# A change to a kernel

A Trainium2 kernel in raw Bass. Each change is traced through the code before it is run; then its result is given, and at the end why.

## The inputs

From the reference program:

~~~python
D_MODEL = 1024
BATCH = 1
SEQ = 256
DEPTH = 2
N_MEM = 256
HEAD_DIM = 64
SWA_HEADS = 8
SWA_KV_HEADS = 2
SWA_GROUP = SWA_HEADS // SWA_KV_HEADS
WINDOW = 128
SB_HEADS = 8
SB_BLOCK = 128
HGRN_HEAD_DIM = 128
HGRN_HEADS = D_MODEL // HGRN_HEAD_DIM
HGRN_CHUNK = 32
XA_HEADS = 4
XA_HEAD_DIM = D_MODEL // XA_HEADS
D_FF = 128 * ((8 * D_MODEL // 3 + 127) // 128)
CONV_WIDTH = 3
ROPE_THETA = 10000.0
EPS = 1e-6
N_EVEN = (DEPTH + 1) // 2
N_ODD = DEPTH // 2
SWA_Q_W = SWA_HEADS * HEAD_DIM
SWA_KV_W = SWA_KV_HEADS * HEAD_DIM
SB_W = SB_HEADS * HEAD_DIM
AB_IN = SWA_Q_W + 2 * SWA_KV_W + 3 * SB_W
AB_OUT = SWA_Q_W + SB_W
N_MIXERS = 2
POOL_WINDOWS = (2, 4, 8, 16)
POOL_GROUPS = len(POOL_WINDOWS)
POOL_GROUP_DIM = D_MODEL // POOL_GROUPS
N_HEADS = 16
N_KV_GROUPS = 4
HEADS_PER_GROUP = N_HEADS // N_KV_GROUPS
HEAD_DIM_2 = D_MODEL // N_HEADS
Q_DIM = N_HEADS * HEAD_DIM_2
KV_DIM = N_KV_GROUPS * HEAD_DIM_2
N_BRANCHES = 3
CMP_STRIDE = 16
CMP_BLOCK = 2 * CMP_STRIDE
def setup_inputs(seed=0):
    out = dict(first_inputs(seed))
    for name, value in second_inputs(seed + 1).items():
        if name != "x":
            out[name + "_2"] = value
    return out
def setup_inputs(seed=0):
    import zlib
    import numpy as np
    out = dict(_drawn_inputs(seed))
    spreads = {}
    factors = {'norm_cross': 8.0,
     'norm_mem': 5.31,
     'swa_q_norm': 5.954,
     'swa_k_norm': 7.579,
     'hgrn_o_norm': 3.441,
     'xa_q_norm': 8.0,
     'xa_k_norm': 7.681,
     'nsa_pe_k_2': 23.017,
     'nsa_pe_v_2': 3.737,
     'swa_sinks': 8.0}
    for name, (base, spread) in spreads.items():
        noise = np.random.default_rng([zlib.crc32(name.encode()), seed]).standard_normal(out[name].shape)
        drawn = base * np.exp(spread * noise) if base else spread * noise
        out[name] = __import__('jax').numpy.asarray(drawn.astype(out[name].dtype))
    for name, factor in factors.items():
        out[name] = (out[name] * factor).astype(out[name].dtype)
    return out
~~~

## The kernel

This version passes the check below. Parts that the changes do not touch are left out, as marked.

~~~python
from contextlib import ExitStack
import concourse.bass as bass
import numpy as np
from concourse import mybir
F32 = mybir.dt.float32
F32R = mybir.dt.float32r
I32 = mybir.dt.int32
U32 = mybir.dt.uint32
ALU = mybir.AluOpType
ACT = mybir.ActivationFunctionType
AX = mybir.AxisListType.X
P = 128
T = 256
D = 1024
NB = D // P
BLK = T
SLOT = 16 * P
QUARTERS = 4
BANKS = 3
RAWS = 6
DEPTH = 4
# ... lines 22 to 24 left out
HALF = MOE_FF // 2
ALPHA = 4.0 ** 0.25
NCMP = 15
MASKED = -1.0e30
HG_LEVELS = 7
ROUND = 1.5 * 2.0 ** 23
_C1 = 6.28125
_C2 = round((2.0 * np.pi - _C1) * 2.0 ** 20) / 2.0 ** 20
TWO_PI = (_C1, _C2, 2.0 * np.pi - _C1 - _C2)
PI = 3.1415925
# ... lines 35 to 41 left out
    for layer in range(2):
# ... lines 43 to 49 left out
    for part in range(2):
# ... lines 51 to 63 left out
FIRST = SLOTS - 8 * PER_EXPERT
AHEAD = 3
STREAM = SLOTS + DEPTH
CONST = {}
# ... lines 68 to 75 left out
PARAM = {}
# ... lines 77 to 81 left out
    PARAM[_name] = (_at, _n)
    _at += _n
N_PARAM = _at
def build(nc, stream, x_in, mem_in, pos_in, params, consts, stage_consts, w1_in, out):
    ctx = ExitStack()
    with ctx:
# ... lines 88 to 90 left out
        def sb(name, cols, dt=F32):
            at = used[0]
# ... lines 93 to 96 left out
        def over(name, first, cols, dt=F32, skip=0):
            return nc.alloc_sbuf_tensor_at(name, [P, cols], dt, offset=placed[first] + skip * 4)
        def sem(name):
            return ctx.enter_context(nc.semaphore(name))
        raw = [sb(f"raw{i}", SLOT) for i in range(RAWS)]
# ... lines 102 to 104 left out
        hh = sb("hh", NB * BLK, F32R)
        hl = sb("hl", NB * BLK, F32R)
        ahi = sb("ahi", HALF * BLK, F32R)
        alo = sb("alo", HALF * BLK, F32R)
        hf = sb("hf", NB * BLK)
        rstd = sb("rstd", BLK)
        const = sb("const", N_CONST)
        par = sb("par", N_PARAM)
        stage = sb("stage", 1024)
        zero = sb("zero", P, F32R)
        small = sb("small", 640)
# ... lines 116 to 119 left out
        hg_values = over("hg_values", "ahi", 2048)
# ... lines 121 to 124 left out
        ident_r = over("ident_r", "const", P, F32R)
        rope_tmp = over("rope_tmp", "alo", 4 * BLK)
        sb_z = over("sb_z", "alo", 3072)
        ps = ctx.enter_context(nc.psum_tensor("ps", [P, 8, 512], F32))
        assert used[0] <= nc.sbuf_base, (used[0], nc.sbuf_base)
        def C(name, a=0, n=None):
            at, size = CONST[name]
            return const[:, at + a:at + (size if n is None else a + n)]
        def R(name, a=0, n=1):
            return par[:, PARAM[name][0] + a:PARAM[name][0] + a + n]
        def W(block, n=1):
            return work[:, block * BLK:(block + n) * BLK]
        def Wc(col, n):
            return work[:, col:col + n]
        def xb(b, n=1):
            return x[:, b * BLK:(b + n) * BLK]
        def banks(b, n=2):
            return ps[:, b:b + n, :].rearrange("p b c -> p (b c)")
        def r3(ap, b):
            return ap.rearrange("p (b c) -> p b c", b=b)
        raw_loaded = [sem(f"raw_loaded{i}") for i in range(RAWS)]
        hi_ready = sem("hi_ready")
        lo_ready = [sem(f"lo_ready{i}") for i in range(RAWS)]
        slot_used = sem("slot_used")
        banks_drained = sem("banks_drained")
# ... lines 150 to 152 left out
        acc_drained = sem("acc_drained")
        dve_step = sem("dve_step")
        act_step = sem("act_step")
# ... lines 156 to 161 stand in the diff
        w1_loaded = sem("w1_loaded")
# ... lines 163 to 168 stand in the diff
        rstd_ready = sem("rstd_ready")
        mean_ready = sem("mean_ready")
        norm_scaled = sem("norm_scaled")
        hi_done = sem("hi_done")
        ln_centred = sem("ln_centred")
        x_ready = sem("x_ready")
        h_ready = sem("h_ready")
# ... lines 176 to 209 left out
        d_ready = sem("d_ready")
# ... lines 211 to 216 stand in the diff
        hg_turned = sem("hg_turned")
        hg_kept = sem("hg_kept")
# ... lines 219 to 309 left out
        CMP_LANE = 66
        CMP_COLS = (20 * BLK, 24 * BLK)
# ... lines 312 to 316 left out
        HG_OUT = [W((2 * s + 8) if s < 4 else (2 * s - 8 if s < 8 else 2 * s), 2) for s in range(16)]
        SCORE_BANK = (0, 6)
        ident = ident_r[:, :].bitcast(F32)
# ... lines 320 to 327 left out
            return 2 + 2 * (u % 2)
# ... lines 329 to 334 stand in the diff
        def xa_bank(pair):
# ... lines 336 to 369 left out
        def wait_lo(eng, g, e=0):
            eng.wait_ge(lo_ready[g % RAWS], e * (PER_EXPERT // RAWS) + (g // RAWS + 1))
        def few_flag(eng):
            eng.wait_ge(few_ready, 1)
# ... lines 374 to 384 stand in the diff
                sp.dma_start(raw[g % RAWS][:, :], stream[source]).then_inc(raw_loaded[g % RAWS], 16)
            def expert_slot(g):
                part, s = divmod(g - FIRST, HALF + HALF // 2)
                return (g - s % 2, s % 2) if s < HALF else (g, None)
            for g in range(RAWS, FIRST):
                load(g, source_of(g))
            with sp.Fori(0, EXPERTS) as e:
                for g in range(FIRST, FIRST + PER_EXPERT):
                    sp.wait_ge(slot_used, e * PER_EXPERT + (g + 1 - RAWS))
                    at, half = expert_slot(g)
                    to = raw[g % RAWS]
                    if half is None:
                        sp.dma_start(to[:, :], stream[e * PER_EXPERT + at]).then_inc(raw_loaded[g % RAWS], 16)
# ... lines 398 to 408 left out
        def _(pool):
            def split_lo(g, e=0, odd=0):
                pool.wait_ge(hi_ready, e * PER_EXPERT + (g + 1))
                nc.gpsimd.tensor_tensor(wlo[g % RAWS][:, :], raw[g % RAWS][:, :], whi[hi_at(g, odd)][:, :].bitcast(F32),
                                        ALU.subtract).then_inc(lo_ready[g % RAWS], 1)
# ... lines 414 to 426 left out
        def _(act):
            chain = [0]
            def link(ins):
                chain[0] += 1
                ins.then_inc(act_step, 1)
                act.wait_ge(act_step, chain[0])
            def split_hi(g, e=0, odd=0):
                act.wait_ge(raw_loaded[g % RAWS], e * (16 * PER_EXPERT // RAWS) + 16 * (g // RAWS + 1))
                if g >= DEPTH:
                    act.wait_ge(slot_used, e * PER_EXPERT + (g - DEPTH + 1))
                nc.scalar.activation(whi[hi_at(g, odd)][:, :], raw[g % RAWS][:, :], ACT.Copy).then_inc(hi_ready, 1)
            def split_phase(name, then=None):
                ph = PHASES[name]
                for s in range(ph.n):
                    split_hi(ph.g + s + DEPTH)
                    if then is not None and s in then:
                        then[s]()
            def load_log_exp():
                act.preload_act_table_set("natural_log_exp_and_others")
            def norm_act(n, count, eps):
                act.wait_ge(sums_ready, n + 1)
                link(nc.scalar.activation(rstd[:, :], ps[:, 7, 0:BLK], ACT.Ln, scale=1.0 / count, bias=eps_ap(eps)))
                nc.scalar.activation(rstd[:, :], rstd[:, :], ACT.Exp, scale=-0.5).then_inc(rstd_ready, 1)
            def round_quarter(c, src):
                nc.scalar.activation(hh[:, c * 512:(c + 1) * 512], src[:, c * 512:(c + 1) * 512], ACT.Copy).then_inc(hi_done, 1)
# ... lines 452 to 459 stand in the diff
                    act.wait_ge(ln_centred, QUARTERS * i + c + 1)
                    nc.scalar.activation(hf[:, c * 512:(c + 1) * 512], x[:, c * 512:(c + 1) * 512], ACT.Square).then_inc(squares_ready, 1)
# ... lines 462 to 468 stand in the diff
                    if c and not last:
                        act.wait_ge(x_ready, QUARTERS * i + c)
                        round_quarter(c - 1, x)
            def eps_ap(eps):
                return C("eps6") if eps == 1e-6 else C("eps5")
# ... lines 474 to 485 left out
            def softmax_act(kind, u0, between=None):
# ... lines 487 to 491 left out
                for step in range(len(us) + 2):
                    if step < len(us):
                        exponentials(kind, u0 + step, P * key_tiles(kind, us[step][1]), SCORE_BANK[(u0 + step) % 2])
                    if step >= 2:
# ... lines 496 to 499 left out
                        nc.scalar.activation(r3(PT[u % 2], 4)[:, :, 0:nk], r3(banks(2), 4)[:, :, 0:nk], ACT.Copy).then_inc(pt_copied, 1)
                    if between is not None and step in between:
# ... lines 502 to 512 stand in the diff
                            gate = Wc(512 * ((ph.g + s) % BANKS), BLK)
                            act.wait_ge(banks_drained, ph.e + s + 1)
                            nc.scalar.activation(gate, gate, ACT.Silu).then_inc(gate_act, 1)
                        else:
                            silu_gate(ph, s)
                        split_hi(ph.g + s + DEPTH)
                    if i == 2:
                        load_log_exp()
            def silu_gate(ph, s):
# ... lines 522 to 524 left out
                nc.scalar.activation(Wc(512 * bank, BLK), ps[:, bank, 0:BLK], ACT.Silu).then_inc(gate_act, 1)
            def xa_act(layer, before):
# ... lines 527 to 549 left out
                for s in range(12):
# ... lines 551 to 566 left out
                    if s == 9:
# ... lines 568 to 570 left out
                        load_log_exp()
                    if s == 10:
                        keep_values(1)
                keep_values(2)
# ... lines 575 to 592 stand in the diff
                nc.scalar.activation(SB_T[u], SB_T[u], ACT.Exp, scale=-1.0).then_inc(sb_exp, 1)
            softmax_act("swa", SWA_U, {u - 1: lambda u=u: sb_small(u) for u in range(4)})
# ... lines 595 to 597 left out
            for u in range(4):
                act.wait_ge(d_ready, u + 1)
                at_least(act, sb_pv_done, u - 1)
# ... lines 601 to 612 stand in the diff
            def gates_of_f():
                act.wait_ge(banks_drained, hg.e + 4)
                nc.scalar.activation(W(32, 8), W(8, 8), ACT.Sigmoid, scale=-1.0)
                nc.scalar.activation(W(8, 8), W(8, 8), ACT.Sigmoid).then_inc(hg_sig, 1)
            def log_decays():
# ... lines 618 to 620 left out
                for h in range(8):
                    ins = nc.scalar.activation(HG_D[0][:, h * BLK:(h + 1) * BLK], W(8 + h), ACT.Ln,
                                               scale=small[:, 440 + h:441 + h], bias=small[:, 432 + h:433 + h])
# ... lines 624 to 626 left out
            def decay_factors(k):
# ... lines 628 to 631 left out
                    nc.scalar.activation(hg_tiles(d)[:, :, 1, :], hg_tiles(W(8, 8))[:, :, 1, :], ACT.Exp).then_inc(hg_e, 1)
# ... lines 633 to 643 stand in the diff
                    log_decays()
                if s == 9:
                    act.wait_ge(hg_s, 3)
                    nc.scalar.activation(HG_A[:, :, 1, :], r3(banks(4), 8), ACT.Copy).then_inc(hg_a, 1)
                if 6 <= s <= 13 and s != 8:
                    decay_factors(s - 4 if s < 8 else s - 5)
# ... lines 650 to 656 stand in the diff
            def out_squares(c):
                act.wait_ge(hg_o, c + 1)
                nc.scalar.activation(hf[:, c * 512:(c + 1) * 512], ps[:, c, :], ACT.Square).then_inc(hg_osq, 1)
            def out_log(c):
                act.wait_ge(hg_osum, c + 1)
                nc.scalar.activation(W(8 + 2 * c, 2), ps[:, 4 + c, :], ACT.Ln, scale=1.0 / 128, bias=C("eps6")).then_inc(hg_ln, 1)
            def out_rstd(c):
# ... lines 664 to 670 stand in the diff
            out_log(0)
# ... lines 672 to 785 left out
        def _(pe):
# ... lines 787 to 791 left out
            def keep_warm(bank, n):
                for _ in range(n):
                    mm(ps[:, bank, 0:BLK], zero[:, :], zero[:, :].unsqueeze(1).to_broadcast([P, 2, P]), start=True, stop=True)
# ... lines 795 to 814 left out
            def proj_pe(name, h, then=None, idle=0, norm=None):
                ph = PHASES[name]
                for s in range(ph.n):
                    proj_slot(ph, s, h=h, idle=0 if s else idle, norm=None if s else norm)
                    if then is not None and s in then:
                        then[s]()
# ... lines 821 to 856 left out
            def norm_pe(n):
                sums_pe(hf, 7, lambda c: pe.wait_ge(squares_ready, QUARTERS * n + c + 1)).then_inc(sums_ready, 1)
# ... lines 859 to 881 left out
            def softmax_pe(kind, u0, o0, q_at, k_at, v_at, cmp=None, between=None):
                us = units(kind)
                branches = 2 if kind == "nsa" else 1
                for step in range(len(us) + 3):
                    if step < len(us):
# ... lines 887 to 898 left out
                        for h in range(4):
                            at = place(kind, h)
# ... lines 901 to 917 left out
                    if step >= 3:
# ... lines 919 to 932 left out
                        for h in range(4):
                            at = 2 * place(kind, h)
# ... lines 935 to 939 left out
            def xa_pe(layer, h):
# ... lines 941 to 1009 left out
                products(0)
# ... lines 1011 to 1019 stand in the diff
                    last = mm(ps[:, 3 + b // 2, (b % 2) * 256:(b % 2 + 1) * 256], C("ones64"), W(18 + b), start=True, stop=True)
                last.then_inc(head_sums, 1)
            def swa_half_turns():
                pe.wait_ge(rope_in, 1)
                for b in range(5):
                    last = mm(ps[:, 3 + b // 2, (b % 2) * 256:(b % 2 + 1) * 256], C("rot"), W(b), start=True, stop=True)
                last.then_inc(rope_rot, 1)
            def swa_key_copies():
                pe.wait_ge(heads_ready, 1)
# ... lines 1029 to 1035 stand in the diff
                for b in range(4):
                    last = turn(ps[:, 5 + tt, b * P:(b + 1) * P], W(14 + b)[:, tt * P:(tt + 1) * P])
            last.then_inc(v_turned, 1)
# ... lines 1039 to 1044 stand in the diff
                    rows = slice(64 * h, 64 * h + 64)
                    for kt in range(2):
# ... lines 1047 to 1069 left out
            for u in range(4):
# ... lines 1071 to 1074 left out
                for h in range(2):
                    for kt in range(2):
                        last = mm(ps[64 * h:64 * h + 64, 4 + 2 * (o % 2), 0:256], Wc(9728 + kt * 512 + (2 * u + h) * 64, 64),
                                  PT[u % 2][:, h * 512 + kt * 256:h * 512 + (kt + 1) * 256], start=(kt == 0), stop=(kt == 1))
                last.then_inc(sb_pv_done, 1)
            proj_pe("ab_out", 2, {1: lambda: norm_pe(1)})
# ... lines 1081 to 1088 stand in the diff
                for tt in range(2):
# ... lines 1090 to 1092 left out
            def hg_scores(k):
                lv, d = HG_ROUNDS[k], HG_D[k % 3]
                pairs = [(0, 1)] if lv == 0 else [(0, 0), (1, 1)]
                if k == 0:
                    pe.wait_ge(hg_kf, 1)
                    pe.wait_ge(banks_drained, hg.e + 8)
# ... lines 1099 to 1108 left out
                last.then_inc(hg_s, 1)
            def after_hg_slot(s):
# ... lines 1111 to 1117 stand in the diff
            pe.wait_ge(hg_a, len(HG_ROUNDS) - 1)
            pe.wait_ge(hg_kept, 4)
            A = lambda h, n: Wc(10240 + h * 384 + n * P, P)
            V = lambda h, t: hg_values[:, t * 1024 + h * P:t * 1024 + (h + 1) * P]
# ... lines 1122 to 1185 left out
            def hidden_layers():
# ... lines 1187 to 1189 left out
                for br in range(2):
                    for j in range(16):
                        at = CMP_COLS[br] + j % 8 * CMP_LANE + j // 8
# ... lines 1193 to 1204 left out
            def compressed_scores():
# ... lines 1206 to 1208 left out
                for qt in range(2):
                    for h in range(16):
                        g, rows = h // 4, slice(64 * (h % 2), 64 * (h % 2) + 64)
                        at = (qt * 8 + h // 2 % 2 * 4 + g) * NCMP
# ... lines 1213 to 1300 left out
            def few_gu(gu, s, e, q):
# ... lines 1302 to 1306 left out
                for c in range(NB // 2):
                    n = e % 2 * NB + s % 2 * 4 + c
                    at = slice(n * P, (n + 1) * P)
# ... lines 1310 to 1422 left out
        def _(dve):
            chain, order = [0], [dve_step]
            V = nc.vector
            def step(ins):
                chain[0] = chain[0] + 1
                ins.then_inc(order[0], 1)
            def sync():
                dve.wait_ge(order[0], chain[0])
            def link(ins):
                step(ins)
                sync()
            def split_lo(g, e=0, odd=0):
                dve.wait_ge(hi_ready, e * PER_EXPERT + (g + 1))
                V.tensor_tensor(wlo[g % RAWS][:, :], raw[g % RAWS][:, :], whi[hi_at(g, odd)][:, :].bitcast(F32),
                                ALU.subtract).then_inc(lo_ready[g % RAWS], 1)
# ... lines 1438 to 1448 stand in the diff
            def proj_add(name, alpha=1.0, square=False, then=None):
                ph = PHASES[name]
                for s in range(ph.n):
                    split_lo(ph.g + s + AHEAD)
                    drain(ph, s, lambda bank, s: V.scalar_tensor_tensor(
                        out=xs(s), in0=xs(s), scalar=alpha, in1=ps[:, bank, :], op0=ALU.mult, op1=ALU.add))
                    if square:
                        dve.wait_ge(banks_drained, ph.e + s + 1)
# ... lines 1457 to 1459 left out
                dve.wait_ge(banks_drained, ph.e + ph.n)
# ... lines 1461 to 1466 left out
            def all_squares(src):
                for c in range(QUARTERS):
                    squares(src, c)
# ... lines 1470 to 1479 left out
            def to_hi(src):
                return lambda c: step(V.tensor_copy(q4(hh, c), q4(src, c)))
            def to_lo(src):
                return lambda c: V.tensor_tensor(q4(hl, c), q4(src, c), q4(hh, c).bitcast(F32), ALU.subtract).then_inc(h_ready, 1)
            def split_h(src):
# ... lines 1485 to 1490 stand in the diff
                    if c < QUARTERS:
                        for b in (2 * c, 2 * c + 1):
                            ins = V.scalar_tensor_tensor(out=hf[:, b * BLK:(b + 1) * BLK], in0=src[:, b * BLK:(b + 1) * BLK],
                                                         scalar=R(gain, at + b), in1=rstd[:, :], op0=ALU.mult, op1=ALU.mult)
                        ins.then_inc(norm_scaled, 1)
                    if c:
                        dve.wait_ge(hi_done, QUARTERS * HI_AT[n] + c)
                        low_quarter(c - 1, hf)
# ... lines 1499 to 1527 left out
            def normalise(kind, u, g, qt, br):
# ... lines 1529 to 1533 left out
                if kind == "nsa":
                    at = 64 + qt * 48 + g * 12
# ... lines 1536 to 1560 left out
            def evacuate(o, blocks, col, bank, width=P):
                b0, n = blocks
                view = lambda t: t[:, :].rearrange("p (b c) -> p b c", b=NB)[:, b0:b0 + n, col:col + width]
# ... lines 1564 to 1570 stand in the diff
                    if ph.kind == "down":
                        for s in range(ph.n):
                            split_lo(ph.g + s + AHEAD)
                        continue
                    first = 0 if i == 0 else HALF
                    for s in range(ph.n):
# ... lines 1577 to 1580 left out
                        if conv:
# ... lines 1582 to 1597 left out
                            ins.then_inc(banks_drained, 1)
                            split_lo(ph.g + s + AHEAD)
                            dve.wait_ge(banks_drained, ph.e + s + 1)
                            dve.wait_ge(gate_act, ph.a + s + 1)
                            link(V.tensor_tensor(f, buf[:, 0:BLK], buf[:, BLK:2 * BLK], ALU.mult))
                        else:
                            split_lo(ph.g + s + AHEAD)
                            dve.wait_ge(gate_act, ph.a + s + 1)
                            V.tensor_tensor(f, buf[:, 0:BLK], ps[:, bank, BLK:2 * BLK], ALU.mult).then_inc(banks_drained, 1)
                            dve.wait_ge(banks_drained, ph.e + s + 1)
                        split_act(s, f)
                for c in range(QUARTERS):
                    if c < QUARTERS - 1:
# ... lines 1611 to 1618 stand in the diff
                link(V.tensor_copy(ahi[:, at], f))
                V.tensor_tensor(alo[:, at], f, ahi[:, at].bitcast(F32), ALU.subtract).then_inc(act_ready, 1)
            def xa(layer, before):
                mem, kv, u0 = W(24, 8), PHASES[f"kv{layer}"], XA_U[layer]
                out = PHASES[before]
                def mem_halves():
                    mem_to_hi = lambda c: step(V.tensor_copy(alo[:, c * 512:(c + 1) * 512], q4(mem, c)))
                    lo_at = lambda c: alo[:, 2048 + c * 512:2560 + c * 512] if c < 3 else ahi[:, 2048:2560]
                    mem_to_lo = lambda c: V.tensor_tensor(lo_at(c), q4(mem, c), alo[:, c * 512:(c + 1) * 512].bitcast(F32),
                                                          ALU.subtract).then_inc(h_ready, 1)
# ... lines 1629 to 1652 left out
                def keep(s):
                    at = 2 * s if s < 4 else (16 + 2 * (s - 4) if s < 8 else 8 + 2 * (s - 8))
                    drain(kv, s, lambda bank, s: V.tensor_copy(W(at, 2), ps[:, bank, :]))
                for s in range(12):
# ... lines 1657 to 1674 left out
                    if 4 <= s < 8:
# ... lines 1676 to 1678 left out
                        V.tensor_tensor(q4(hf, s - 4), W(16 + 2 * (s - 4), 2), W(16 + 2 * (s - 4), 2), ALU.mult).then_inc(xa_squares, 1)
                for pair in range(2):
# ... lines 1681 to 1683 left out
                    V.memset(small[:, 638 + pair:639 + pair], 0.0).then_inc(h_ready, 2)
                proj_add(f"o{layer}", square=True)
            def attention_whole(outputs):
                dve.wait_ge(o_drained, outputs)
                V.memset(small[:, 639:640], 0.0).then_inc(h_ready, QUARTERS)
            def rope(dst, rot_ps, n, cos, sin, tmp):
                wide = lambda t: t.unsqueeze(1).to_broadcast([P, n, t.shape[-1]])
# ... lines 1691 to 1720 stand in the diff
            def swa_normed():
                dve.wait_ge(head_rstd, 1)
                step(V.scalar_tensor_tensor(out=W(0, 4), in0=W(0, 4), scalar=R("swa_q"), in1=W(23, 4), op0=ALU.mult, op1=ALU.mult))
                V.scalar_tensor_tensor(out=W(4), in0=W(4), scalar=R("swa_k"), in1=W(27), op0=ALU.mult, op1=ALU.mult).then_inc(rope_in, 1)
            def swa_rope():
# ... lines 1726 to 1728 left out
                dve.wait_ge(sines_ready, 1)
                rope(W(0, 5), banks(3, 3)[:, 0:5 * BLK], 5, W(34), W(33), W(28, 5)).then_inc(heads_ready, 1)
# ... lines 1731 to 1737 stand in the diff
            V.tensor_copy(W(38, 4), banks(5)).then_inc(v_copied, 1)
            dve.wait_ge(stage_loaded, 16)
            def sb_masked(u):
                dve.wait_ge(z_ready, u + 1)
                V.tensor_tensor(r3(SB_Z[u], 2), r3(banks(sb_bank(u)), 2), stage[:, 512:1024].unsqueeze(1).to_broadcast([P, 2, 512]),
                                ALU.add).then_inc(z_masked, 1)
# ... lines 1744 to 1746 left out
            for st in range(9):
                if st < 4:
                    u = st
                    dve.wait_ge(soft_ready, u + 1)
                    V.scalar_tensor_tensor(out=SB_T[u], in0=SB_Z[u], scalar=0.0, in1=SB_T[u], op0=ALU.max, op1=ALU.add).then_inc(sp_ready, 1)
                if 1 <= st < 5:
                    u = st - 1
                    dve.wait_ge(cs_ready, u + 1)
                    V.tensor_tensor(SB_Z[u], SB_Z[u], banks(2 * (u % 2)), ALU.subtract).then_inc(d_ready, 1)
# ... lines 1756 to 1759 left out
                    evacuate(o, (4 + u, 1), 0, 4 + 2 * (o % 2), BLK)
# ... lines 1761 to 1768 stand in the diff
            dve.wait_ge(hg_lb_exp, 1)
            link(V.tensor_tensor(small[:, 440:448], small[:, 416:424], small[:, 424:432], ALU.add))
# ... lines 1771 to 1779 stand in the diff
            def hg_keys():
# ... lines 1781 to 1785 left out
            def scan_decays():
                dve.wait_ge(hg_log, 1)
                sync()
                V.tensor_tensor_scan(W(8, 8), hf[:, :], HG_D[0], 0.0, ALU.mult, ALU.add).then_inc(hg_scan, 1)
# ... lines 1790 to 1815 left out
            def keep(k):
# ... lines 1817 to 1819 left out
                at = 0 if lv == "diag" else lv
# ... lines 1821 to 1823 left out
                for tt in range(2):
                    ins = V.copy_predicated(HG_A[:, :, 2 * tt, :], mask.unsqueeze(1).to_broadcast([P, 8, P]),
                                            hg_tiles(banks(4, 4))[:, :, tt, :])
                    if tt == 0:
                        if k == len(HG_ROUNDS) - 1:
                            ins.then_inc(hg_first_half, 1)
# ... lines 1830 to 1839 stand in the diff
                    scan_decays()
# ... lines 1841 to 1847 left out
                if s in (6, 7):
# ... lines 1849 to 1854 stand in the diff
                step(V.scalar_tensor_tensor(out=W(16 + 2 * c, 2), in0=ps[:, c, :], scalar=R("o_norm"), in1=W(24 + 2 * c, 2),
                                            op0=ALU.mult, op1=ALU.mult))
            def normed(c):
                dve.wait_ge(hg_orstd, c + 1)
                V.tensor_tensor(W(16 + 2 * c, 2), W(16 + 2 * c, 2), W(8 + 2 * c, 2), ALU.mult).then_inc(norm_scaled, 1)
            def out_low(c):
                dve.wait_ge(hi_done, QUARTERS * HI_AT["hg"] + c + 1)
# ... lines 1862 to 2189 left out
def _constants():
# ... lines 2191 to 2220 left out
    ang = lane * t[None].astype(np.float32)
    nsa = np.concatenate([by_query(k <= q), np.cos(ang), np.sin(ang)], 1)
    stages = [attn, np.concatenate(levels, 1), pool, nsa]
    return consts, np.stack([np.asarray(s, np.float32) for s in stages])
def _stream(v):
    parts = [_block_slots(v["ab_w_in"][0]), _block_slots(v["ab_w_out"][0])]
    for layer in range(2):
# ... lines 2228 to 2238 left out
def kernel(**inputs):
# ... lines 2240 to 2242 left out
    stream = _stream(v)
# ... lines 2244 to 2255 left out
    params = np.concatenate([p[n] for n in PARAM], 1)
# ... lines 2257 to 2272 left out
~~~

## The check

Each version is built for the chip and then run in the instruction-level simulator with its race detector on. The run must end, and the outputs must be finite and agree with the reference within bounds. A version can fail by a data race, a semaphore race, a deadlock, NaN or inf, wrong values, a read of memory that it has not written, or a refusal by the build. The simulator fills memory that was never written with NaN and refuses most reads of bytes that still belong to an earlier tile.

## Change 1, to the kernel above

~~~diff
--- before.py
+++ after.py
@@ -156,6 +156,7 @@
         last_step = sem("last_step")
         params_loaded = sem("params_loaded")
         x_loaded = sem("x_loaded")
+        gain_loaded = sem("gain_loaded")
         positions_loaded = sem("positions_loaded")
         stage_loaded = sem("stage_loaded")
         mem_loaded = sem("mem_loaded")
@@ -163,6 +164,7 @@
         angles_ready = sem("angles_ready")
         sines_ready = sem("sines_ready")
         zero_ready = sem("zero_ready")
+        ident_ready = sem("ident_ready")
         out_stored = sem("out_stored")
         squares_ready = sem("squares_ready")
         sums_ready = sem("sums_ready")
@@ -211,6 +213,8 @@
         a_ready = sem("a_ready")
         sb_pv_done = sem("sb_pv_done")
         hg_lb = sem("hg_lb")
+        hg_rstd_ps = sem("hg_rstd_ps")
+        hg_rstd_kept = sem("hg_rstd_kept")
         hg_lb_exp = sem("hg_lb_exp")
         hg_lb_ready = sem("hg_lb_ready")
         hg_scan = sem("hg_scan")
@@ -329,6 +333,8 @@
         def key_tiles(kind, qt):
             return 1 if kind != "xa" and qt == 0 else 2
         HI_AT = {0: 0, 2: 1, 3: 2, 4: 3, "hg": 4, 6: 5, 7: 6, "pool": 7, "ln0": 8, "ln1": 9}
+        SCALED_AT = {2: 0, 3: 1, "hg": 2, 6: 3, 7: 4, "ln": 5}
+        HG_RSTD = 448
         POOL_PAD = 16
         def pool_sums(i):
             return Wc(4352 * i, NB * (POOL_PAD + BLK)).rearrange("p (b t) -> p b t", b=NB)
@@ -374,11 +380,15 @@
             return eng.value_load(few[0:1, 0:1]) > 0
         @block.sync
         def _(sp):
+            gains = PARAM["norm_mix"][1]
             sp.dma_start(x[:, :], x_in).then_inc(x_loaded, 16)
+            sp.dma_start(par[:, 0:gains], params[:, 0:gains]).then_inc(gain_loaded, 16)
+            for k in range(2):
+                sp.dma_start(raw[k][:, :], stream[k]).then_inc(raw_loaded[k], 16)
             sp.dma_start(const[:, :], consts).then_inc(params_loaded, 16)
-            sp.dma_start(par[:, :], params).then_inc(params_loaded, 16)
+            sp.dma_start(par[:, gains:], params[:, gains:]).then_inc(params_loaded, 16)
             sp.dma_start(Wc(10752, 256).bitcast(I32), pos_in).then_inc(positions_loaded, 16)
-            for k in range(RAWS):
+            for k in range(2, RAWS):
                 sp.dma_start(raw[k][:, :], stream[k]).then_inc(raw_loaded[k], 16)
             def load(g, source):
                 sp.wait_ge(slot_used, g + (1 - RAWS))
@@ -452,8 +462,14 @@
             def rms_act(n):
                 norm_act(n, D, 1e-6)
                 for c in range(QUARTERS):
-                    act.wait_ge(norm_scaled, QUARTERS * HI_AT[n] + c + 1)
+                    act.wait_ge(norm_scaled, QUARTERS * SCALED_AT[n] + c + 1)
                     round_quarter(c, hf)
+            def round_gained(c, at):
+                for b in (2 * c, 2 * c + 1):
+                    ins = nc.scalar.activation(hh[:, b * BLK:(b + 1) * BLK], xb(b), ACT.Copy, scale=R("norm_mix", at + b))
+                ins.then_inc(hi_done, 1)
+            def x_squares(c):
+                nc.scalar.activation(hf[:, c * 512:(c + 1) * 512], x[:, c * 512:(c + 1) * 512], ACT.Square).then_inc(squares_ready, 1)
             def layer_norm_act(i):
                 last = i >= 2
                 for c in range(QUARTERS):
@@ -462,7 +478,7 @@
                 norm_act(8 + i, D, 1e-5)
                 for c in range(QUARTERS + 1):
                     if c < QUARTERS:
-                        act.wait_ge(norm_scaled, QUARTERS * (7 + i) + c + 1)
+                        act.wait_ge(norm_scaled, QUARTERS * (SCALED_AT["ln"] + i) + c + 1)
                         for b in (2 * c, 2 * c + 1):
                             ins = nc.scalar.activation(xb(b), xb(b), ACT.Identity, bias=R("ln_b", 8 * i + b))
                         ins.then_inc(x_ready, 1)
@@ -502,11 +518,14 @@
                         between[step]()
                 if kind != "swa":
                     load_log_exp()
-            def ffn_act(layer, conv):
+            def ffn_act(layer, conv, before_last=None):
                 for i in range(4):
                     ph = PHASES[f"ffn{layer}_{i}"]
                     if ph.kind == "down":
-                        split_phase(ph.name)
+                        for s in range(ph.n):
+                            if before_last is not None and i == 3 and s == ph.n - 1:
+                                before_last()
+                            split_hi(ph.g + s + DEPTH)
                         continue
                     for s in range(ph.n):
                         if conv:
@@ -575,18 +594,29 @@
                 keep_turned(1)
                 keep_values(3, (kv.g + 10) % BANKS)
                 split_phase(f"o{layer}")
-            for g in range(DEPTH):
+            act.wait_ge(x_loaded, 16)
+            act.wait_ge(gain_loaded, 16)
+            for c in range(QUARTERS):
+                round_gained(c, 0)
+            split_hi(0)
+            for c in range(QUARTERS):
+                x_squares(c)
+            for g in range(1, DEPTH):
                 split_hi(g)
             act.dma_start(stage[:, :], stage_consts[STAGE["attn"]]).then_inc(stage_loaded, 16)
-            act.wait_ge(angles_ready, 1)
-            nc.scalar.activation(W(33, 2), W(33, 2), ACT.Sin).then_inc(sines_ready, 1)
             load_log_exp()
-            rms_act(0)
+            act.wait_ge(params_loaded, 32)
+            def first_rstd():
+                norm_act(0, D, 1e-6)
+            def sines():
+                act.wait_ge(angles_ready, 1)
+                nc.scalar.activation(W(33, 2), W(33, 2), ACT.Sin).then_inc(sines_ready, 1)
+                load_log_exp()
             def swa_rstd():
                 act.wait_ge(head_sums, 1)
                 link(nc.scalar.activation(W(23, 5), banks(3, 3)[:, 0:5 * BLK], ACT.Ln, scale=1.0 / 64, bias=C("eps6")))
                 nc.scalar.activation(W(23, 5), W(23, 5), ACT.Exp, scale=-0.5).then_inc(head_rstd, 1)
-            split_phase("ab_in", {3: swa_rstd})
+            split_phase("ab_in", {0: first_rstd, 1: sines, 3: swa_rstd})
             def sb_small(u):
                 act.wait_ge(z_masked, u + 1)
                 link(nc.scalar.activation(SB_T[u], SB_Z[u], ACT.Abs))
@@ -601,12 +631,14 @@
                 nc.scalar.activation(PT[u % 2], SB_Z[u], ACT.Exp).then_inc(a_ready, 1)
             xa_act(0, "ab_out")
             rms_act(3)
-            ffn_act(0, True)
+            def hg_input():
+                for c in range(QUARTERS):
+                    act.wait_ge(acc_drained, c + 1)
+                    round_gained(c, 8)
+            ffn_act(0, True, hg_input)
+            for c in range(QUARTERS):
+                x_squares(c)
             act.dma_start(stage[:, :], stage_consts[STAGE["hgrn"]]).then_inc(stage_loaded, 16)
-            for c in range(QUARTERS):
-                act.wait_ge(acc_drained, c + 1)
-                nc.scalar.activation(hf[:, c * 512:(c + 1) * 512], x[:, c * 512:(c + 1) * 512], ACT.Square).then_inc(squares_ready, 1)
-            rms_act(4)
             act.wait_ge(hg_lb, 1)
             nc.scalar.activation(small[:, 416:432], small[:, 400:416], ACT.Exp).then_inc(hg_lb_exp, 1)
             hg = PHASES["hg_in"]
@@ -633,11 +665,16 @@
                 else:
                     nc.scalar.activation(d, d, ACT.Exp).then_inc(hg_e, 1)
             for s in range(hg.n):
-                if s >= 8:
+                if 8 <= s < 12:
                     act.wait_ge(slot_used, hg.g + s + 1)
                     act.wait_ge(banks_drained, hg.e + s)
                     nc.scalar.activation(HG_OUT[s], ps[:, (hg.g + s) % BANKS, :], ACT.Copy).then_inc(banks_drained, 1)
                 split_hi(hg.g + s + DEPTH)
+                if s == 0:
+                    norm_act(4, D, 1e-6)
+                if s == 2:
+                    act.wait_ge(hg_rstd_ps, 1)
+                    nc.scalar.activation(small[:, HG_RSTD:HG_RSTD + 2], ps[:, 7, 256:258], ACT.Copy).then_inc(hg_rstd_kept, 1)
                 if s == 3:
                     gates_of_f()
                 if s == 4:
@@ -650,7 +687,12 @@
                 if 10 <= s <= 13:
                     j = s - 10
                     act.wait_ge(hg_turned, j + 1)
-                    nc.scalar.activation(r3(hg_values[:, :], 2)[:, :, j * 256:(j + 1) * 256], r3(ps[:, 3, :], 2), ACT.Copy).then_inc(hg_kept, 1)
+                    act.wait_ge(hg_rstd_kept, 1)
+                    for tt in range(2):
+                        ins = nc.scalar.activation(hg_values[:, tt * 1024 + j * 256:tt * 1024 + (j + 1) * 256],
+                                                   ps[:, 3, tt * 256:(tt + 1) * 256], ACT.Copy,
+                                                   scale=small[:, HG_RSTD + tt:HG_RSTD + tt + 1])
+                    ins.then_inc(hg_kept, 1)
             act.wait_ge(banks_drained, hg.e + hg.n)
             nc.scalar.activation(W(24, 8), W(24, 8), ACT.Silu).then_inc(hg_gate, 1)
             load_log_exp()
@@ -664,7 +706,7 @@
                 act.wait_ge(hg_ln, c + 1)
                 nc.scalar.activation(W(8 + 2 * c, 2), W(8 + 2 * c, 2), ACT.Exp, scale=-0.5).then_inc(hg_orstd, 1)
             def out_round(c):
-                act.wait_ge(norm_scaled, QUARTERS * HI_AT["hg"] + c + 1)
+                act.wait_ge(norm_scaled, QUARTERS * SCALED_AT["hg"] + c + 1)
                 round_quarter(c, W(16, 8))
             out_squares(0)
             out_squares(1)
@@ -1011,9 +1053,11 @@
                 turn_values(3, (kv.g + 10) % BANKS)
                 products(1)
                 proj_pe(f"o{layer}", h + 2)
-            pe.wait_ge(params_loaded, 32)
             pe.wait_ge(zero_ready, 1)
-            norm_pe(0)
+            keep_warm(7, 85)
+            def first_sums():
+                pe.wait_ge(params_loaded, 32)
+                norm_pe(0)
             def swa_sums():
                 pe.wait_ge(head_sq, 1)
                 for b in range(5):
@@ -1029,7 +1073,7 @@
                 for g in range(2):
                     last = mm(ps[:, 3, g * 256:(g + 1) * 256], C(f"dup{g}"), W(4), start=True, stop=True)
                 last.then_inc(dup_ready, 1)
-            proj_pe("ab_in", 1, idle=10, norm=0, then={3: swa_sums, 5: swa_half_turns, 7: swa_key_copies})
+            proj_pe("ab_in", 1, then={0: first_sums, 3: swa_sums, 5: swa_half_turns, 7: swa_key_copies})
             pe.wait_ge(banks_drained, PHASES["ab_in"].e + PHASES["ab_in"].n)
             for tt in range(2):
                 turn(ps[:, 4, tt * P:(tt + 1) * P], W(5)[:, tt * P:(tt + 1) * P])
@@ -1039,6 +1083,7 @@
             pe.wait_ge(dup_copied, 1)
             pe.wait_ge(v_copied, 1)
             pe.wait_ge(mask_rounded, 1)
+            pe.wait_ge(ident_ready, 1)
             def sb_scores(u):
                 at_least(pe, z_masked, u - 1)
                 for h in range(2):
@@ -1081,8 +1126,12 @@
             xa_pe(0, 3)
             norm_pe(3)
             ffn_pe(0, 6, norm=3, idle=18)
-            norm_pe(4)
             hg = PHASES["hg_in"]
+            def hg_rstd_columns():
+                pe.wait_ge(rstd_ready, 5)
+                for tt in range(2):
+                    last = mm(ps[:, 7, 256 + tt:257 + tt], rstd[:, tt * P:(tt + 1) * P], ident[:, 0:1], start=True, stop=True)
+                last.then_inc(hg_rstd_ps, 1)
             def hg_turn_values(j):
                 pe.wait_ge(banks_drained, hg.e + 9 + j)
                 at_least(pe, hg_kept, j)
@@ -1111,7 +1160,8 @@
                 hg_scores(s - 7)
                 if 9 <= s <= 12:
                     hg_turn_values(s - 9)
-            proj_pe("hg_in", 7, idle=18, norm=4, then={s: lambda s=s: after_hg_slot(s) for s in range(7, hg.n)})
+            proj_pe("hg_in", 7, then={0: lambda: norm_pe(4), 1: hg_rstd_columns,
+                                      **{s: lambda s=s: after_hg_slot(s) for s in range(7, hg.n)}})
             pe.wait_ge(banks_drained, hg.e + hg.n)
             keep_warm(0, 10)
             pe.wait_ge(hg_first_half, 1)
@@ -1438,11 +1488,13 @@
             def drain(ph, s, write):
                 dve.wait_ge(slot_used, ph.g + s + 1)
                 write((ph.g + s) % BANKS, s).then_inc(banks_drained, 1)
-            def proj_copy(name, b0, then=None):
+            def proj_scaled(name, n, then=None):
                 ph = PHASES[name]
                 for s in range(ph.n):
                     split_lo(ph.g + s + AHEAD)
-                    drain(ph, s, lambda bank, s: V.tensor_copy(Wc(s * 512 + b0 * BLK, 512), ps[:, bank, :]))
+                    if s == 0:
+                        dve.wait_ge(rstd_ready, n + 1)
+                    drain(ph, s, lambda bank, s: times_rstd(W(2 * s, 2), bank))
                     if then is not None and s in then:
                         then[s]()
                 dve.wait_ge(banks_drained, ph.e + ph.n)
@@ -1485,6 +1537,15 @@
                 staged(to_hi(src), to_lo(src))
             def low_quarter(c, src):
                 to_lo(src)(c)
+            def low_gained(n, c, at):
+                dve.wait_ge(hi_done, QUARTERS * HI_AT[n] + c + 1)
+                for b in (2 * c, 2 * c + 1):
+                    cols = slice(b * BLK, (b + 1) * BLK)
+                    ins = V.scalar_tensor_tensor(out=hl[:, cols], in0=x[:, cols], scalar=R("norm_mix", at + b), in1=hh[:, cols].bitcast(F32),
+                                                 op0=ALU.mult, op1=ALU.subtract)
+                ins.then_inc(h_ready, 1)
+            def times_rstd(out_ap, bank):
+                return V.tensor_tensor(r3(out_ap, 2), r3(ps[:, bank, :], 2), rstd[:, :].unsqueeze(1).to_broadcast([P, 2, BLK]), ALU.mult)
             def rms_norm(n, src, gain, at):
                 dve.wait_ge(rstd_ready, n + 1)
                 for c in range(QUARTERS + 1):
@@ -1564,7 +1625,7 @@
                 src = banks(bank)[:, 0:n * width].rearrange("p (b c) -> p b c", b=n)
                 link(V.tensor_copy(view(hh), src))
                 V.tensor_tensor(view(hl), src, view(hh).bitcast(F32), ALU.subtract).then_inc(o_drained, 1)
-            def conv_ffn(layer, l, alpha):
+            def conv_ffn(layer, l, alpha, after=None):
                 conv = l is not None
                 for i in range(4):
                     ph = PHASES[f"ffn{layer}_{i}"]
@@ -1611,8 +1672,13 @@
                         dve.wait_ge(acc_ready, (QUARTERS - 1) * layer + c + 1)
                     else:
                         dve.wait_ge(slot_used, ph.g + ph.n)
+                    if after is not None and c == QUARTERS - 1:
+                        after(0)
                     V.scalar_tensor_tensor(out=xs(c), in0=xs(c), scalar=alpha, in1=ps[:, 3 + c, :], op0=ALU.mult,
                                            op1=ALU.add).then_inc(acc_drained, 1)
+                if after is not None:
+                    for c in range(1, QUARTERS):
+                        after(c)
                 dve.wait_ge(acc_drained, QUARTERS * (layer + 1))
             def split_act(s, f):
                 at = slice(s * BLK, (s + 1) * BLK)
@@ -1691,30 +1757,32 @@
                 link(V.tensor_tensor(r3(tmp, n), r3(rot_ps, n), wide(sin), ALU.mult))
                 link(V.tensor_tensor(r3(dst, n), r3(dst, n), wide(cos), ALU.mult))
                 return V.tensor_tensor(dst, dst, tmp, ALU.add)
-            V.memset(zero[:, :].bitcast(F32), 0.0)
+            V.memset(zero[:, :].bitcast(F32), 0.0).then_inc(zero_ready, 1)
+            dve.wait_ge(x_loaded, 16)
+            dve.wait_ge(gain_loaded, 16)
+            for c in range(QUARTERS):
+                low_gained(0, c, 0)
+            for g in range(AHEAD):
+                split_lo(g)
             dve.wait_ge(params_loaded, 32)
-            V.tensor_copy(ident_r[:, :], C("ident")).then_inc(zero_ready, 1)
+            V.tensor_copy(ident_r[:, :], C("ident")).then_inc(ident_ready, 1)
             def round_mask(loads):
                 dve.wait_ge(stage_loaded, 16 * loads)
                 V.tensor_copy(mask_r[:, :], stage[:, 0:512]).then_inc(mask_rounded, 1)
-            dve.wait_ge(positions_loaded, 16)
-            ang, turns, pos = W(43), W(44), W(42)
-            link(V.tensor_copy(ang, pos.bitcast(I32)))
-            link(V.tensor_scalar(ang, ang, C("invf"), None, ALU.mult))
-            link(V.tensor_scalar(turns, ang, float(1.0 / (2.0 * np.pi)), ROUND, ALU.mult, ALU.add))
-            link(V.tensor_scalar(turns, turns, ROUND, None, ALU.subtract))
-            for part in TWO_PI:
-                link(V.scalar_tensor_tensor(out=ang, in0=turns, scalar=-part, in1=ang, op0=ALU.mult, op1=ALU.add))
-            link(V.tensor_scalar(W(33), ang, PI, -PI, ALU.min, ALU.max))
-            link(V.tensor_scalar(ang, ang, float(np.pi / 2), None, ALU.add))
-            link(V.tensor_scalar(turns, ang, PI, float(-2 * np.pi), ALU.is_gt, ALU.mult))
-            link(V.tensor_tensor(ang, ang, turns, ALU.add))
-            V.tensor_scalar(W(34), ang, PI, -PI, ALU.min, ALU.max).then_inc(angles_ready, 1)
-            dve.wait_ge(x_loaded, 16)
-            all_squares(x)
-            for g in range(AHEAD):
-                split_lo(g)
-            rms_norm(0, x, "norm_mix", 0)
+            def angles():
+                dve.wait_ge(positions_loaded, 16)
+                ang, turns, pos = W(43), W(44), W(42)
+                link(V.tensor_copy(ang, pos.bitcast(I32)))
+                link(V.tensor_scalar(ang, ang, C("invf"), None, ALU.mult))
+                link(V.tensor_scalar(turns, ang, float(1.0 / (2.0 * np.pi)), ROUND, ALU.mult, ALU.add))
+                link(V.tensor_scalar(turns, turns, ROUND, None, ALU.subtract))
+                for part in TWO_PI:
+                    link(V.scalar_tensor_tensor(out=ang, in0=turns, scalar=-part, in1=ang, op0=ALU.mult, op1=ALU.add))
+                link(V.tensor_scalar(W(33), ang, PI, -PI, ALU.min, ALU.max))
+                link(V.tensor_scalar(ang, ang, float(np.pi / 2), None, ALU.add))
+                link(V.tensor_scalar(turns, ang, PI, float(-2 * np.pi), ALU.is_gt, ALU.mult))
+                link(V.tensor_tensor(ang, ang, turns, ALU.add))
+                V.tensor_scalar(W(34), ang, PI, -PI, ALU.min, ALU.max).then_inc(angles_ready, 1)
             def swa_squares():
                 dve.wait_ge(banks_drained, 3)
                 V.tensor_tensor(W(18, 5), W(0, 5), W(0, 5), ALU.mult).then_inc(head_sq, 1)
@@ -1731,7 +1799,7 @@
             def swa_keys_copied():
                 dve.wait_ge(dup_ready, 1)
                 V.tensor_copy(W(35, 2), ps[:, 3, :]).then_inc(dup_copied, 1)
-            proj_copy("ab_in", 0, {1: lambda: round_mask(1), 2: swa_squares, 4: swa_normed, 6: swa_rope, 8: swa_keys_copied})
+            proj_scaled("ab_in", 0, {0: angles, 1: lambda: round_mask(1), 2: swa_squares, 4: swa_normed, 6: swa_rope, 8: swa_keys_copied})
             step(V.tensor_scalar(W(6, 4), W(6, 4), 64 ** -0.5, None, ALU.mult))
             dve.wait_ge(v_turned, 1)
             step(V.tensor_copy(W(37), ps[:, 4, 0:256]))
@@ -1761,8 +1829,7 @@
             attention_whole(SB_O + 4)
             xa(0, "ab_out")
             rms_norm(3, x, "norm_ffn", 0)
-            conv_ffn(0, 0, 1.0)
-            rms_norm(4, x, "norm_mix", 8)
+            conv_ffn(0, 0, 1.0, lambda c: low_gained(4, c, 8))
             link(V.tensor_tensor(small[:, 408:416], R("lb", 0, 8), R("lb", 8, 8), ALU.max))
             step(V.tensor_tensor(small[:, 400:408], R("lb", 0, 8), small[:, 408:416], ALU.subtract))
             V.tensor_tensor(small[:, 408:416], R("lb", 8, 8), small[:, 408:416], ALU.subtract).then_inc(hg_lb, 1)
@@ -1771,9 +1838,6 @@
             link(V.reciprocal(small[:, 440:448], small[:, 440:448]))
             link(V.tensor_tensor(small[:, 432:440], small[:, 424:432], small[:, 440:448], ALU.mult))
             V.tensor_scalar(small[:, 440:448], small[:, 432:440], -1.0, 1.0, ALU.mult, ALU.add).then_inc(hg_lb_ready, 1)
-            dve.wait_ge(h_ready, QUARTERS * 7)
-            link(V.memset(hf[:, :], 1.0))
-            step(V.memset(hf[:, 0:NB * BLK:P], 0.0))
             step(V.memset(W(40, 12), 0.0))
             hg = PHASES["hg_in"]
             b, q, key = W(8, 8), W(0, 8), W(32, 8)
@@ -1830,10 +1894,18 @@
                         else:
                             step(ins)
                 ins.then_inc(hg_a, 1)
+            def gate_drain(s):
+                dve.wait_ge(banks_drained, hg.e + s)
+                drain(hg, s, lambda bank, s: times_rstd(HG_OUT[s], bank))
             for s in range(hg.n):
                 split_lo(hg.g + s + AHEAD)
+                if s == 0:
+                    dve.wait_ge(rstd_ready, 5)
                 if s < 8:
-                    drain(hg, s, lambda bank, s: V.tensor_copy(HG_OUT[s], ps[:, bank, :]))
+                    drain(hg, s, lambda bank, s: times_rstd(HG_OUT[s], bank))
+                if s == 1:
+                    link(V.memset(hf[:, :], 1.0))
+                    step(V.memset(hf[:, 0:NB * BLK:P], 0.0))
                 if s == 4:
                     hg_keys()
                 if s == 5:
@@ -1849,6 +1921,9 @@
                     decays(s - 4)
                 if 9 <= s <= 13:
                     decays(s - 5)
+                if s >= 13:
+                    gate_drain(s - 1)
+            gate_drain(15)
             keep(8)
             def gated(c):
                 dve.wait_ge(hg_osq, c + 1)
~~~

### Trace

1. Hunks in order.
- New semaphores `gain_loaded`, `ident_ready`, `hg_rstd_ps`, `hg_rstd_kept`; table `SCALED_AT`; columns `small[:, 448:450]`.
- SP: `par` is loaded in two parts, and `raw[0]`, `raw[1]` load before `const`.
- ACT: `round_gained` and `x_squares` are added; `norm_scaled` waits are renumbered; `before_last` is added in `ffn_act`; start order changes; HGRN slots 12 to 15 lose their ACT drain; values are scaled at the turned copy.
- - PE: `keep_warm(7, 85)` is added; `norm_pe(0)` and `norm_pe(4)` move behind slot 0; two one-column matmuls go to `ps[:, 7, 256:258]`.
- DVE: `low_gained`, `times_rstd` and `gate_drain` are added; angles move behind slot 0; the `hf` memsets move to HGRN slot 1.

2. Algebra. Each output column (token) of a projection is linear in its input column, so rstd per token can follow the matmul. `rstd` comes from `ps[:, 7, 0:BLK]`, with tokens along the free axis. `times_rstd` broadcasts it over two blocks as [P, 2, 256], matching the bank. It has one PSUM and one SBUF input, which VectorE allows. The low half is `(x * gain) - hh`, by `op0=ALU.mult, op1=ALU.subtract`. The form is right.

3. Par halves. `par[:, 0:gains]` covers `R("norm_mix")` only if `norm_mix` is first in `PARAM`. The table's lines are left out, so nothing is guessed. `gains` is the entry's size and `at` reaches 8 + 7, consistent with 16 columns. Two DMAs still make `params_loaded` 32. Each `raw[k]` is loaded once.

4. Start, possible deadlock. ACT waits for x and gain, rounds four quarters (`hi_done` 4), runs `split_hi(0)`, squares (`squares_ready` 4), then `split_hi` 1 to 3. DVE `low_gained(0, c, 0)` waits `hi_done` c+1, gives `h_ready` 4, then splits 0 to 2. PE can use slot 0. ACT `split_hi(4)` needs `slot_used` 1, then `first_rstd` needs sums, which PE issues after slot 0. DVE `split_lo(3)` needs `hi_ready` 4, already met, then waits `rstd_ready` 1. Only afterwards does it drain bank 0, which PE needs again at slot 3. `sines` at ACT slot 1 needs `angles_ready`, from DVE after drain 0. No cycle.

5. Are constants read too early? ACT waits `params_loaded, 32` before `eps_ap`; PE waits the same in `first_sums`. The waits close this.

6. Identity. PE now waits only `zero_ready` at first, and `turn(ps[:, 4, ...])` comes before the `ident_ready` wait. Could it read `ident_r` while DVE writes it? `turn` follows the wait on banks_drained `ab_in.e + ab_in.n`, whose increments come from DVE drains issued after the identity copy. The Trainium skill's ScalarE/VectorE queue description is strict FIFO, and its VectorE page says the next op does not start until the pipe empties. It warns that this is not a visibility fence for a same-engine dependent read; here the reader is PE behind a later DVE instruction's completion, many linked instructions on. The suspicion closes on `V.tensor_copy(ident_r...)` preceding those linked angle steps.

7. Counters. `hi_done` still gets four increments for each of 0, 2, 3, 4, "hg", so `HI_AT[4]` = 3 gives waits 13 to 16. `norm_scaled` loses norms 0 and 4: 2, 3, hg, 6, 7 become 0 to 4. The layer norm base moves from 7 to 5, equal to `SCALED_AT["ln"]`. `h_ready` still gains four from each `low_gained` set. `rstd_ready` 5 belongs to norm 4, the fifth.

8. End of ffn0. Let N = ph.g + ph.n = hg.g. ACT calls `hg_input` before `split_hi(N + 3)` and has split through N + 2, so `hi_ready` is N + 3. DVE's last `split_lo(N + 2)` needs exactly N + 3. PE needs weights only through N - 1, so it can give `slot_used` N. DVE drains c = 0, 1, 2, calls `after(0)` (waits `hi_done` 13), then c = 3. ACT's first quarter needs only `acc_drained` 1, so `hi_done` 13 comes without the fourth drain. The fourth ACT quarter waits `acc_drained` 4, which DVE issues after `after(0)`. No cycle, by an exact margin.

9. Overwriting `hh` and `hl`. `acc_drained` 1 follows `acc_ready` 1 in the last down phase, behind the gate/up matmuls that read `hh`; matmuls complete in order by the Trainium skill's TensorE page. `hl` is written after `slot_used` N. Each `low_gained` reads x after `hi_done`, itself behind the matching `acc_drained`. Ordered.

10. HGRN start. ACT's squares fill `hf` after `acc_drained` 4. PE runs slot 0, then `norm_pe(4)`; ACT slot 0 gives rstd. DVE `split_lo(hg.g + 3)` needs `hi_ready` hg.g + 4, given by ACT's last ffn split. The lower-bound exchange `hg_lb` / `hg_lb_exp` depends on neither PE nor rstd. DVE memsets `hf` in slot 1, after `rstd_ready` 5, hence after PE read the squares; `link` orders the two overlapping memsets. The removed `h_ready` wait guarded `low_quarter` reads that no longer exist here.

11. Bank 7 columns. `rstd[:, tt*P:(tt+1)*P]` transposed times `ident[:, 0:1]` gives rstd[0, token] per output partition. PE waits `rstd_ready` 5, so ACT's Ln read is over. The second start clears written bits, not data, per the Trainium skill's PSUM page. ACT reads behind `hg_rstd_ps`. Could PE's scores overwrite bank 7 first? `hg_scores(0)` waits `hg_kf`; ACT's copy at slot 2 precedes the sigmoids of slot 3, from which the keys are made. `hg_keys`'s own wait is in left-out lines, but keys need the sigmoid result.

12. Value scale. The old copy put half tt at `hg_values` tt*1024 + j*256; the two new copies do likewise from `ps[:, 3, tt*256:...]`, scaled by column 448 + tt. Partition is token, so the scale is per token. `hg_rstd_kept` orders the scalar pointer read. ACTIVATE takes a [128,1] scale by the ScalarE page. `small` has 640 columns; 448 and 449 lie past the printed 400:448.

13. Gate drains. Slots 8 to 11 stay on ACT. DVE drains 12 at iteration 13, then 13, 14, and 15 after the loop. Iteration 13: `split_lo` index 16 needs `slot_used` 13, so slot 12, whose bank was freed by ACT's drain 9. Slot 14 needs drain 11, still ACT. Slot 15 needs drain 12, made at iteration 13 before DVE needs slot 15. ACT iteration 15's split needs slot 15, not a drain of 15. `gate_drain` waits hg.e + s, so the two engines' increments are strictly ordered. Silu waits hg.e + 16. Score and keep waits are partly left out; `hg_scores(7)` follows slot 14. No cycle shows.

14. Rstd lifetime. `rstd` must survive DVE's drain 15. PE waits hg.e + hg.n before its output phase, and the next norm's sums come later. In `ab_in`, `norm_pe(1)` sits in `ab_out`, behind DVE's attention results. No overwrite appears.

15. Weighing. The riskiest change is ACT's `acc_drained` wait before the last ffn split, closed by `hi_ready` N + 3 meeting `split_lo(N + 2)` exactly. Next is identity before `ident_ready`, closed by the wait on the ninth drain. What remains is `PARAM` order and unseen uses of `small`. No printed line yields a fault, so a pass is forecast.

Verdict before the run: it passes the check (chance of passing: 84 in 100).

### Result

The version passed the check. It also gave the right result on a Trainium2 chip.

## Why change 1 passed

A near version read memory that it had not written, or went out of bounds:

~~~text
RuntimeError: Attempt to read data for sbuf tensor const_72 (id: 30) accessed memory that's potentially conflicting with
  - ident_r_86 (line 98, 
~~~

From that version to this one:

~~~diff
--- before.py
+++ after.py
@@ -1131,5 +1131,5 @@
                 pe.wait_ge(rstd_ready, 5)
                 for tt in range(2):
-                    last = mm(ps[:, 7, 256 + tt:257 + tt], rstd[:, tt * P:(tt + 1) * P], C("ident", 0, 1), start=True, stop=True)
+                    last = mm(ps[:, 7, 256 + tt:257 + tt], rstd[:, tt * P:(tt + 1) * P], ident[:, 0:1], start=True, stop=True)
                 last.then_inc(hg_rstd_ps, 1)
             def hg_turn_values(j):
~~~

The most delicate access is the new one-column operand in `hg_rstd_columns`. `ident_r = over("ident_r", "const", P, F32R)` lays a second tensor over the first bytes of `const`, and DVE fills it with `V.tensor_copy(ident_r[:, :], C("ident"))`. After that write the simulator counts those bytes as `ident_r`'s.

The near version gave the matmul `C("ident", 0, 1)`, a slice of `const`, long after that copy. The message names exactly this pair: a read of `const_72` conflicting with `ident_r_86`. This version reads `ident[:, 0:1]`, where `ident = ident_r[:, :].bitcast(F32)`, so the read goes through the tensor that was written. That rule, read overlaid bytes under the name of their last writer, comes from the message and the aliasing code.

The order also holds. PE waits `ident_ready` before the attention scores, far ahead of this matmul. The copy's own read of `const` is legal because it comes before the write takes the bytes over. The identity's 0 and 1 should survive the rounding, so on a chip the near version likely reads the same values; that is not run.

The trace in hindsight. The forecast was right. Step 11 was the deciding place: it named `ident[:, 0:1]` as the operand but closed only the arithmetic and bank 7. It never asked which tensor name owns the bytes, and step 6 covered only the timing of the identity copy. So the pass was reached without closing the risk that the near version met. Steps 3 (`PARAM` order), 11 (the wait in `hg_keys`), 12 (other users of `small`) and 13 (score and keep waits) rested on left-out lines. The passing run and the right chip result settle those doubts for the outputs.

To carry over. When a change adds a read of a constant whose bytes another tensor overlays, check that the operand is taken through the tensor that wrote those bytes last, as well as that the write is ordered before the read.
